# A change to a kernel

A Trainium2 kernel in raw Bass. Each change is traced through the code before it is run; then its result is given, and at the end why.

## The inputs

From the reference program:

~~~python
D_MODEL = 1024
BATCH = 1
SEQ = 512
DEPTH = 1
HEAD_DIM = 128
N_HEADS = D_MODEL // HEAD_DIM
GDN_HEADS = N_HEADS // 2
NSA_HEADS = N_HEADS - GDN_HEADS
GDN_WIDTH = GDN_HEADS * HEAD_DIM
NSA_WIDTH = NSA_HEADS * HEAD_DIM
GDN_CONV = 4
GDN_CHUNK = 64
CMP_BLOCK = 32
CMP_STRIDE = 16
SEL_BLOCK = 64
N_SELECT = 16
WINDOW = 512
Q_BLOCK = 128
D_FF = 2816
FFN_CONV = 3
N_GATES = 3
IN_SPLITS = (GDN_WIDTH, GDN_WIDTH, GDN_WIDTH, GDN_WIDTH, GDN_HEADS, GDN_HEADS,
             NSA_WIDTH, HEAD_DIM, HEAD_DIM, HEAD_DIM, HEAD_DIM, HEAD_DIM, HEAD_DIM,
             N_GATES * NSA_HEADS)
N_IN = 4 * GDN_WIDTH + 2 * GDN_HEADS + NSA_WIDTH + 6 * HEAD_DIM + N_GATES * NSA_HEADS
EPS = 1e-6
NEG_INF = -1e30
FORCE_BONUS = 1e4
CHUNK = 64
N_META = 16
META_PAD = (CHUNK - N_META % CHUNK) % CHUNK
RMS_EPS = 1e-6
GLA_HEADS = 4
GLA_DK = D_MODEL // 8
GLA_DV = D_MODEL // 4
GLA_GATE_RANK = 16
GLA_GATE_NORM = 16.0
GLA_QK = GLA_HEADS * GLA_DK
GLA_VW = GLA_HEADS * GLA_DV
def setup_inputs(seed=0):
    out = dict(first_inputs(seed))
    for name, value in second_inputs(seed + 1).items():
        if name != "x":
            out[name + "_2"] = value
    return out
def setup_inputs(seed=0):
    import zlib
    import numpy as np
    out = dict(_drawn_inputs(seed))
    spreads = {}
    factors = {'norm1_w': 4.274,
     'gdn_out_norm_w': 5.154,
     'nsa_q_norm_w': 8.0,
     'nsa_k_norm_cmp': 29.367,
     'nsa_k_norm_slc': 8.0,
     'nsa_k_norm_win': 8.0,
     'cmp_k_pos': 8.0,
     'cmp_v_pos': 61.259,
     'norm2_w': 3.692,
     'ffn_conv_b': 3.82,
     'gla_b_gate_2': 2.83,
     'gla_norm_w_2': 98.561,
     'ssd_d_2': 200.0,
     'ssd_norm_w_2': 182.304,
     'ln_final_w_2': 22.825,
     'ln_mix_w_2': 3.583,
     'ssd_conv_b_2': 32.753,
     'ln_ffn_w_2': 64.0}
    for name, (base, spread) in spreads.items():
        noise = np.random.default_rng([zlib.crc32(name.encode()), seed]).standard_normal(out[name].shape)
        drawn = base * np.exp(spread * noise) if base else spread * noise
        out[name] = __import__('jax').numpy.asarray(drawn.astype(out[name].dtype))
    for name, factor in factors.items():
        out[name] = (out[name] * factor).astype(out[name].dtype)
    return out
~~~

## The kernel

This version passes the check below. Parts that the changes do not touch are left out, as marked.

~~~python
import concourse.bass as bass
from concourse import mybir
from contextlib import ExitStack
F32 = mybir.dt.float32
R32 = mybir.dt.float32r
U32 = mybir.dt.uint32
ALU = mybir.AluOpType
ACT = mybir.ActivationFunctionType
AX = mybir.AxisListType
M, A_, S_ = ALU.mult, ALU.add, ALU.subtract
NEG = -1e30
EPS = 1e-6
class Mark:
    def __init__(self, name, sem, base):
        self.name, self.sem, self.base = name, sem, base
# ... lines 16 to 18 left out
    def wait_ge(self, mark, v):
        v += mark.base
        if v > self.met.get(mark.sem.name, 0):
            self.e.wait_ge(mark.sem, v)
            self.met[mark.sem.name] = v
    def then_inc(self, ins, mark):
        ins.then_inc(mark.sem, 1)
        self.sent[mark.name] = self.sent.get(mark.name, 0) + 1
        self.end = (mark, self.sent[mark.name])
    def settle(self):
        self.wait_ge(*self.end)
CHAINS = [
# ... lines 31 to 39 stand in the diff
    [("at_pv", 16), ("go_mm2", 8), ("ss_mm", 32)],
    [("g3_mm", 26), ("gsq_mm", 4), ("cb_mm", 4)],
    [("gall", 4), ("sg_mm", 16)],
    [("scv", 1), ("st_sq", 40)],
# ... lines 44 to 50 stand in the diff
    [("u_sr", 5), ("g1_sc", 5), ("go_hi", 4), ("gk_x", 4), ("pj_t", 16)],
    [("w1a", 10), ("g0_ex", 1), ("g2_sc", 5), ("go_c", 8), ("pj_tM", 4)],
# ... lines 53 to 66 stand in the diff
    [("dc_v", 3), ("g1_dv", 21), ("gk_c", 4), ("xd", 32)],
    [("g2_dv", 21), ("gkd", 4), ("yi", 16)],
    [("g3_dv", 21), ("gS0", 4), ("yp", 16)],
# ... lines 70 to 87 left out
def weave(*gens):
    gens = [[g, n, 0.0] for g, n in gens]
    while gens:
        for x in list(gens):
            x[2] += x[1]
            while x[2] >= 1:
                x[2] -= 1
                if next(x[0], 0) == 0:
                    gens.remove(x)
                    break
                yield
def together(*gens):
    for _ in weave(*gens):
# ... lines 101 to 108 left out
def ts(e, out, a, s1, op0, s2=None, op1=None):
    if op1 is None:
        return e.tensor_scalar(out, a, s1, None, op0)
    return e.tensor_scalar(out, a, s1, s2, op0, op1)
def stt(e, out, a, x, b, op0, op1):
    return e.scalar_tensor_tensor(out=out, in0=a, scalar=x, in1=b, op0=op0, op1=op1)
def bc(ap, n):
    a = ap.unsqueeze(2)
    return a.to_broadcast([a.shape[0], a.shape[1], n])
def rep(ap, n):
    a = ap.unsqueeze(1)
# ... lines 120 to 124 left out
CONST = {}
GT = 128
ND = 512 - GT
# ... lines 128 to 164 left out
def _plan():
# ... lines 166 to 185 left out
    want("ada", 9, 10, 2048, False)
    want("win1", 11, 12, 2048)
    want("ada", 10, 12, 2048, False)
    want("win1t", 0, 1, 2048)
    want("ada", 12, 24, 2048, False)
# ... lines 191 to 212 left out
def _build(nc, D, ctx):
    s = Sems(nc, ctx)
    def sb(name, shape, dt=F32, c=ctx):
        return c.enter_context(nc.sbuf_tensor(name, shape, dt))
    cst = sb("cst", [128, D["consts"].shape[1]])
    C = {k: cst[:, o:o + n] for k, (o, n) in CONST.items()}
# ... lines 219 to 239 left out
    ident = C["ident"]
    pm = bank[7]
    xd_ = nc.dram_tensor("x_spill", (128, 8, 512), F32).ap()
    gs_ = nc.dram_tensor("gate_spill", (128, 4, 512), F32).ap()
    yd_ = nc.dram_tensor("y_spill", (128, 8, 512), F32).ap()
    gg_ = nc.dram_tensor("gla_gates", (128, 16, 512), F32).ap()
# ... lines 246 to 252 stand in the diff
                sb(f"nr_{i}", [128, 4], F32, c))
    nb = {}
# ... lines 255 to 295 left out
    with ExitStack() as ar:
        x1 = sb("x1", [128, 8, 512], F32, ar)
        nb[1] = norm_bufs(1, ar)
        nb[2] = nb[1]
# ... lines 300 to 305 stand in the diff
        with ExitStack() as am:
            vt = sb("vt", [128, 4, 1024], F32, am)
# ... lines 308 to 311 left out
            msk = sb("msk", [128, 1024], U32, am)
# ... lines 313 to 322 left out
        with ExitStack() as a2:
            oh = sb("oh", [128, 8, 512], R32, a2)
            ol = sb("ol", [128, 8, 512], R32, a2)
# ... lines 326 to 376 left out
    gsel = sb("gsel", [128, 2, 128], U32)
    with ExitStack() as ar:
        s_ = sb("s_", [128, 16, 128], F32, ar)
        sr = sb("sr", [128, 256], F32, ar)
        top = sb("top", [128, 16, 16], F32, ar)
        tix = sb("tix", [128, 16, 16], U32, ar)
        sel = sb("sel", [128, 3, 128], F32, ar)
        red8 = sb("red8", [128, 2, 8], F32, ar)
        tops = [top, cols[:, 0:256].rearrange("p (n k) -> p n k", n=16), top, top]
        tixs = [tix, cst[:, 256:512].bitcast(U32).rearrange("p (n k) -> p n k", n=16), tix, tix]
        Ah = [sb(f"Ah{j}", [128, 4, 128], F32, ar) for j in range(2)]
        Bh = [sb(f"Bh{j}", [128, 4, 128], F32, ar) for j in range(2)]
        ub = [sb(f"ub{j}", [128, 1024], F32, ar) for j in range(2)]
# ... lines 390 to 395 stand in the diff
    best, pix, pa = by_h8(spare[:, 5, :]), by_h8(spare[:, 6, :].bitcast(U32)), by_h8(spare[:, 7, :].bitcast(U32))
    hT = hhu[:, :, 16:16 + GT]
# ... lines 398 to 404 stand in the diff
        pl = [sb(f"pl{j}", [128, 2, ND], R32, ar) for j in range(2)]
        with ExitStack() as a2:
# ... lines 407 to 410 left out
        fin = sb("fin", [128, 8, 512], F32, ar)
# ... lines 412 to 464 left out
    def end_sc(a):
        a.then_inc(a.e.activation(dots[:, 0:1], C["ones"][:, 0:1], ACT.Copy), s("sc_end"))
    def end_ve(v):
        v.then_inc(v.e.memset(dots[:, 1:2], 0.0), s("ve_end"))
    def arrive(line, k):
        line.wait_ge(s("sc_end"), k)
        line.wait_ge(s("ve_end"), k)
# ... lines 472 to 495 left out
    def dense(p, name, n0, n1, per, kt, rhs, ready, place, free, sem, v0, s0=0):
# ... lines 497 to 559 left out
    def norm_table(a):
        a.then_inc(a.e.activation(dots[:, 0:1], C["ones"][:, 0:1], ACT.Sqrt), s("sc"))
# ... lines 562 to 573 left out
    def norm_roots(a, i, src):
# ... lines 575 to 579 left out
        a.then_inc(a.e.activation(dots[:, 0:1], C["ones"][:, 0:1], ACT.Sqrt), s("sc"))
# ... lines 581 to 591 left out
    def norm_mean(v, i):
        nr = nb[i][2]
        v.wait_ge(s("st_mm"), 8 + i)
        v.then_inc(ts(v.e, nr[:, :], sum_bank(i)[:, 0:4], 1.0 / 1024, M, EPS, A_), s("ve"))
        v.settle()
        v.then_inc(v.e.reciprocal(nr[:, :], nr[:, :]), s("st_rc"))
    def norm_ve(v, i, src, wcol, shift=None, out=None):
# ... lines 599 to 608 left out
        for k in range(8):
            if out is not None:
                v.then_inc(stt(v.e, out[:, k, :], src[:, k, :], wcol[:, k:k + 1], bank[6][:, :], M, M), s("fin"))
# ... lines 612 to 614 left out
            v.then_inc(stt(v.e, nq[k % 3][:, :], src[:, k, :], wcol[:, k:k + 1], bank[6][:, :], M, M), s("nq"))
# ... lines 616 to 623 left out
    def ada_ve(v, i, k0, k1):
        v.wait_ge(s("scv"), 1)
        v.wait_ge(s(f"ring{SLOT['ada', i] % 4}"), 16 * (SLOT["ada", i] // 4 + 1))
        if i >= 19 and k0 == 0:
            v.wait_ge(s("ada"), ada_at[i - 3])
# ... lines 629 to 637 left out
    def ada_pe(p, i):
# ... lines 639 to 642 left out
        p.then_inc(ins, s("ada"))
# ... lines 644 to 661 left out
    def first_sc(a):
        a.e.dma_start(cols[:, :], D["cols"]).then_inc(s("cols").sem, 16)
        a.e.dma_start(cst[:, :], D["consts"]).then_inc(s("consts").sem, 16)
# ... lines 665 to 674 left out
    def first_ve(v):
# ... lines 676 to 681 left out
        v.wait_ge(s("ada"), 6)
# ... lines 683 to 686 left out
        v.then_inc(stt(v.e, scl[:, 0:8], modc[:, 8:16], 1.0, cc["norm1"], A_, M), s("mods"))
# ... lines 688 to 740 left out
    def units_mean(v, x):
# ... lines 742 to 745 left out
        v.then_inc(ts(v.e, ur[r, c], bank[7][r, c], f, M, EPS, A_), s("ve"))
        v.settle()
        v.then_inc(v.e.reciprocal(ur[r, c], ur[r, c]), s("u_rc"))
    def units_scale(v, x):
        for j in range(*UNITS[x]):
            src, _, fac = unit[j]
            v.wait_ge(s("u_all"), j + 1)
            v.then_inc(stt(v.e, src, src, fac, bank[4 + j % 3][:, 0:src.shape[1]], M, M), s("u_fin"))
# ... lines 754 to 772 left out
    def blocks_ve(v, c):
# ... lines 774 to 778 left out
        v.then_inc(v.e.tensor_tensor(blk[:, 0:16, :], src[:, :, 0:31], bc(pos[:, 0:16], 31), A_), s("ve"))
        v.then_inc(v.e.tensor_tensor(blk[:, 16:32, :], src[:, :, 1:32], bc(pos[:, 16:32], 31), A_), s("blk"))
# ... lines 781 to 784 left out
    def decay_pe(p):
# ... lines 786 to 788 left out
        p.then_inc(mm(p, bank[3][:, 0:16], [(C["upper"], g16)], check=False), s("dc_mm"))
        p.then_inc(mm(p, bank[3][:, 16:32], [(C["ones"], g16)], check=False), s("dc_mm"))
# ... lines 791 to 808 left out
    def decay_ve(v):
# ... lines 810 to 812 left out
        v.then_inc(ts(v.e, nA[:, :], nA[:, :], -1.0, M), s("ve"))
# ... lines 814 to 816 left out
        v.then_inc(stt(v.e, u, u, 0.0, sm["v"][:, :, :], ALU.max, A_), s("ve"))
# ... lines 818 to 841 left out
    def meta_mean(v):
        v.wait_ge(s("me_mm"), 1)
        v.then_inc(ts(v.e, rst2[:, :], bank[7][:, 64:80], 1.0 / 1024, M, EPS, A_), s("ve"))
# ... lines 845 to 1079 left out
    def lane_sc(a, j):
# ... lines 1081 to 1088 left out
        for i, what in enumerate(LANE):
# ... lines 1090 to 1103 left out
            elif what == "X0":
                a.then_inc(a.e.activation(t["X"], ps, ACT.Copy), sc)
# ... lines 1106 to 1109 left out
    def lane_ve(v, j):
        t, dv = chunk(j), s(f"g{j}_dv")
        ps = quad(bank[j][:, :])
        tt = v.e.tensor_tensor
        AT, XT, Y, X = t["AT"][:, :, :], t["XT"][:, :, :], t["Y"][:, :, :], t["X"]
        for _ in range(j):
            yield
        for i, what in enumerate(LANE):
# ... lines 1118 to 1123 left out
            if what == "v":
                v.then_inc(tt(t["v"], ps, bc(sm["beta"][:, j, :], 128), M), dv)
            elif what == "beta":
                v.then_inc(tt(AT, ps, Y, M), dv)
                v.then_inc(tt(Y, Y, rep(C["upper"], 4), M), s("ve"))
# ... lines 1129 to 1131 left out
            elif what == "qk":
# ... lines 1133 to 1135 left out
                v.then_inc(tt(XT, AT, rep(C["lvl0"], 4), M), s("ve"))
                v.settle()
                v.then_inc(tt(XT, rep(ident, 4), XT, S_), s(f"g{j}_rd"))
            elif what[0] == "Y":
                v.then_inc(tt(Y, ps, rep(C["lvl" + what[1]], 4), M), dv)
            elif what[0:2] == "XT":
                v.then_inc(tt(XT, XT, ps, S_), dv)
            else:
                v.then_inc(tt(X, X, ps, S_), dv)
# ... lines 1145 to 1216 left out
    def chain_ve(v):
        tt = v.e.tensor_tensor
        for n, step in enumerate(CHAIN):
# ... lines 1220 to 1222 left out
            for mt in range(4):
# ... lines 1224 to 1239 left out
                if n == at:
                    r = gor[:, mt, :]
                    v.wait_ge(s("go_mm"), mt + 1)
                    v.then_inc(ts(v.e, r, bank[3][:, 0:4], 1 / 128, M, EPS, A_), s("ve"))
                    v.settle()
                    v.then_inc(v.e.reciprocal(r, r), s("go_rc"))
                if n == CHAIN_AT["all", mt]:
                    v.wait_ge(s("go_all"), mt + 1)
                    v.wait_ge(s("gzl"), 16)
                    v.then_inc(stt(v.e, t["out"], t["out"], cc["gdnn"], quad(bank[3][:, :]), M, M), s("ve"))
# ... lines 1250 to 1342 left out
    def attn_ve(v):
# ... lines 1344 to 1348 left out
        for n in range(51):
            if n < 48:
                ps, s4 = bank[4 + n % 2], st[:, n % 8, :]
                v.wait_ge(s("at_s"), n + 1)
                v.then_inc(v.e.tensor_reduce(s4[:, 0:1], ps[:, 0:span_of(n)], AX.X, ALU.max), s("ve"))
                v.settle()
                v.then_inc(ts(v.e, s4[:, 1:2], s4[:, 0:1], -1e25, ALU.max, -SCL, M), s("at_mx"))
            if 1 <= n < 49:
# ... lines 1357 to 1360 left out
                v.then_inc(ts(v.e, s4[:, 3:4], s4[:, 2:3], 1e-30, ALU.max, gates[:, mt, 3 * h + br:3 * h + br + 1], M),
# ... lines 1362 to 1386 left out
    def mixer_ve(v):
# ... lines 1388 to 1391 left out
        v.wait_ge(s("ada"), ada_at[23])
        v.then_inc(v.e.tensor_tensor(modc[:, 16:48], pm[:, 16:48], cc["adab"][:, 16:48], A_), s("ve"))
        v.settle()
        v.then_inc(stt(v.e, scl[:, 8:16], modc[:, 32:40], 1.0, cc["norm2"], A_, M), s("ve"))
# ... lines 1396 to 1468 left out
    def res_ve(v, z, n, gate, sem):
        v.wait_ge(s("ff"), z + 1)
        v.then_inc(stt(v.e, x1[:, n, :], bank[z % 6][:, :], modc[:, gate + n:gate + n + 1], x1[:, n, :], M, A_), sem)
    def ffn_ve(v):
        arrive(v, 3)
# ... lines 1474 to 1482 left out
        for half in range(2):
            for n in range(22):
# ... lines 1485 to 1489 left out
                v.then_inc(ts(v.e, c[:, :], ps[:, :], w[:, 2:3], M, w[:, 3:4], A_), s("ve"))
                v.settle()
                v.then_inc(stt(v.e, c[:, 1:512], ps[:, 0:511], w[:, 1:2], c[:, 1:512], M, A_), s("ve"))
                v.settle()
                v.then_inc(stt(v.e, c[:, 2:512], ps[:, 0:510], w[:, 0:1], c[:, 2:512], M, A_), s("fc"))
# ... lines 1495 to 1502 left out
            for n in range(8):
                res_ve(v, 8 + 30 * half + 22 + n, n, 40, s("rd"))
                if half:
                    norm_add(v, 2, n - 1)
                if half and n == 7:
# ... lines 1508 to 1513 stand in the diff
        for i in range(4):
            w = tiles(take(p, "qk2", i), 2, 8)
# ... lines 1516 to 1538 left out
        def decays():
            p.wait_ge(s("g2w"), 16)
            for h in range(4):
                p.wait_ge(*((s("glo"), 2) if h < 2 else (s("G"), h - 1)))
                p.then_inc(mm(p, bank[4 + h % 2][:, :], [(g2w[:, 128 * h:128 * h + 128], glo[:, 16:528])]), s("G_mm"))
# ... lines 1544 to 1546 left out
            p.then_inc(ins, s("G_mm"))
        for i in range(4):
# ... lines 1549 to 1563 left out
            p.then_inc(mm3(p, bank[6 + i % 2][:, 0:256], [(mk(k), w(k)) for k in range(8)]), s("vm_mm"))
            gone("v2", i, s("vm_mm"), i + 1)
    def gla_in_sc(a):
        arrive(a, 4)
# ... lines 1568 to 1589 left out
    def gla_in_ve(v):
# ... lines 1591 to 1597 left out
                v.then_inc(v.e.tensor_copy(km[:, n - 4, :], ps[:, 0:16]), s("ve"))
# ... lines 1599 to 1608 left out
        for h in range(4):
            v.wait_ge(s("G_mm"), h + 1)
            v.then_inc(ts(v.e, G[:, h, :], bank[4 + h % 2][:, :], cc["bgate"][:, h:h + 1], A_), s("G"))
        v.wait_ge(s("G_mm"), 5)
# ... lines 1613 to 1616 left out
        for i in range(4):
            v.wait_ge(s("vm_mm"), i + 1)
# ... lines 1619 to 1640 left out
    def logs_ve(v):
        parts = ((lt, flat(G[:, :, :])), (ltm, flat(Gm[:, :, :])))
        v.wait_ge(s("gln"), 2)
        for l, z in parts:
            v.then_inc(stt(v.e, l, z, 0.0, l, ALU.min, S_), s("ve"))
        v.settle()
        for l, z in parts:
            v.then_inc(ts(v.e, l, l, 1 / 16, M), s("ve"))
        v.settle()
        for h in range(4):
            v.then_inc(v.e.tensor_tensor_scan(G[:, h, :], C["notfirst"], lt[:, 512 * h:512 * h + 512], 0.0, M, A_),
# ... lines 1652 to 1657 left out
    def gprep_sc(a, h):
        a.wait_ge(s("gcum"), 1)
        if h:
            a.wait_ge(s("gkd_mm"), h)
# ... lines 1662 to 1671 left out
    def gprep_ve(v, h):
        tt = v.e.tensor_tensor
# ... lines 1674 to 1684 left out
        v.then_inc(tt(kn, kh, eN, M), s("gkn"))
        v.then_inc(v.e.tensor_copy(glg[h % 2][:, :].unsqueeze(2), by8(eG)[:, :, 63:64]), s("ve"))
# ... lines 1687 to 1690 left out
        v.then_inc(ts(v.e, kdm[:, :], Gm[:, h, :], Gm[:, h, 15:16], S_, -1.0, M), s("gk_d"))
# ... lines 1692 to 1700 left out
    def gscan_pe(p):
# ... lines 1702 to 1721 left out
        for h in range(5):
# ... lines 1723 to 1733 left out
            if here:
# ... lines 1735 to 1739 left out
                p.then_inc(ins, s("gkd_mm"))
# ... lines 1741 to 1748 left out
            if here:
                qe = E[f"qe{h % 2}"]
                p.wait_ge(s("gkn"), h + 1)
# ... lines 1752 to 1821 left out
    def gscan_ve(v):
        def scan(h, c2):
            v.wait_ge(s("gS_mm"), 4 * h + c2 + 1)
            for c in range(2 * c2, min(2 * c2 + 2, 7)):
                v.settle()
                v.then_inc(stt(v.e, Sg[:, c + 1, :], Sg[:, c, :], glg[h % 2][:, c:c + 1],
                               bank[c2 % 2][:, 256 * (c % 2):256 * (c % 2) + 256], M, A_), s("gS"))
        v.wait_ge(s("msk"), 16)
        for h in range(5):
# ... lines 1831 to 1835 left out
            if here:
                v.wait_ge(s("gkd_mm"), h + 1)
                v.then_inc(ts(v.e, kdt[:, 0, :], bank[2][:, :], C["col01"][:, 0:1], M), s("ve"))
                v.then_inc(ts(v.e, kdt[:, 1, :], bank[2][:, :], C["col01"][:, 1:2], M), s("gkd"))
# ... lines 1840 to 1860 left out
            if h:
# ... lines 1862 to 1864 left out
                v.then_inc(ts(v.e, glr[:, :], bank[5][:, 0:4], 1 / 256, M, EPS, A_), s("ve"))
# ... lines 1866 to 1887 left out
        for k in range(9):
# ... lines 1889 to 1893 left out
            if k:
                v.wait_ge(s("oh"), k)
                v.then_inc(v.e.tensor_tensor(ol[:, k - 1, :], oT[:, k - 1, :], oh[:, k - 1, :].bitcast(F32), S_), s("ol"))
# ... lines 1897 to 1975 left out
    def project_pe(p, T):
# ... lines 1977 to 1984 left out
        if T == 6:
            p.wait_ge(s("up"), 8)
            p.wait_ge(s("dt_av"), 1)
            p.then_inc(mm(p, bank[3][:, 0:160], [(C["cum64"], flat(av[:, :, :]))], check=False), s("dt_c"))
            p.then_inc(mm(p, bank[3][:, 160:320], [(C["same64"], flat(av[:, :, :]))], start=False, check=False), s("dt_c"))
# ... lines 1990 to 2131 left out
    def project_ve(v, T):
        tt = v.e.tensor_tensor
        decays_ve(v, T)
        g, i = T // 20, T % 20
        if T < 80 and 3 <= i <= 13 and i % 2:
# ... lines 2137 to 2145 left out
            elif n >= 2:
                v.wait_ge(s("t_mm"), 4 * g + n - 1)
            elif g:
                v.wait_ge(s("t_mm"), 4 * g + n - 1)
            v.then_inc(ts(v.e, o, r[:, 3:531], w[:, 3:4], M, w[:, 4:5], A_), s("ve"))
            for d in (1, 2, 3):
                v.settle()
                v.then_inc(stt(v.e, o, r[:, 3 - d:531 - d], w[:, 3 - d:4 - d], o, M, A_), s("ve") if d < 3 else s("cv2"))
# ... lines 2154 to 2158 left out
        if 20 <= T <= 80 and i == 0:
            v.wait_ge(s("cb_mm"), g)
            v.then_inc(tt(sets[(g - 1) % 2]["cb"][:, :, :], quad(bank[2][:, :]), rep(C["same64"], 4), M), s("pj_cb"))
    def decays_ve(v, T):
        tt = v.e.tensor_tensor
# ... lines 2164 to 2173 left out
        if T == 4:
            v.wait_ge(s("dt_x"), 2)
            v.then_inc(stt(v.e, dtt[:, :, :], dtt[:, :, :], 0.0, x, ALU.max, A_), s("ve"))
            v.then_inc(ts(v.e, eac[:, 1, :], eac[:, 0, :], -1.0, M), s("ve"))
# ... lines 2178 to 2181 left out
            v.then_inc(ts(v.e, a2[:, :, 0:32], av[:, 0:4, :], C["col01"][:, 0:1], M), s("ve"))
            v.then_inc(ts(v.e, a2[:, :, 32:64], av[:, 0:4, :], C["col01"][:, 1:2], M), s("dt_av"))
        if T == 7:
            v.wait_ge(s("dt_c"), 2)
            v.then_inc(v.e.tensor_copy(flat(ac[:, :, :]), bank[3][:, 0:160]), s("ve"))
            v.settle()
            v.then_inc(ts(v.e, nac[:, :, :], ac[:, 0:4, :], -1.0, M), s("ve"))
            v.then_inc(tt(dtx, bank[3][:, 160:320], flat(ac[:, :, :]), S_), s("dt_v"))
        if T == 10:
# ... lines 2191 to 2194 left out
            v.then_inc(ts(v.e, t8[:, :, 0, :], x[:, 0:4, :], C["col01"][:, 0:1], M), s("ve"))
            v.then_inc(ts(v.e, t8[:, :, 1, :], x[:, 0:4, :], C["col01"][:, 1:2], M), s("ve"))
            v.then_inc(v.e.tensor_copy(te[:, 8, :], x[:, 4, :]), s("ve"))
    def scan_pe(p, t, o):
# ... lines 2199 to 2245 left out
        elif j == 3 and o in ((8, 12) if g < 3 else (8,)):
# ... lines 2247 to 2249 left out
            for n in range(4) if g == 3 else (0, 1) if o == 8 else (2, 3):
                if n >= 2 and g < 3:
                    p.wait_ge(s("yl"), 4 * g + n - 1)
                if n >= 2 and g == 3:
                    p.wait_ge(s("gbs"), 5 + n)
# ... lines 2255 to 2295 left out
    def scan_ve(v, t, o):
# ... lines 2297 to 2299 left out
        tt = v.e.tensor_tensor
        def add(c):
# ... lines 2302 to 2305 left out
            v.then_inc(tt(by_h(s1), by_h(s0), bc(eal[:, c, hs], 64), M), s("ve"))
# ... lines 2307 to 2309 left out
        def weigh(c):
            if 8 * g + c >= 1:
                v.wait_ge(s("ss_mm"), 8 * g + c)
            v.then_inc(tt(by_h(xe[(c + 1) % 2][:, :]), by_h(xsg[:, j, :]), bc(te[:, c, hs], 64), M), s("xe"))
        if o == -3 and j == 0:
# ... lines 2315 to 2318 left out
            v.then_inc(tt(by_h(xe[0][0:16, :]), by_h(xsm), bc(te[0:16, 8, hs], 64), M), s("xe"))
# ... lines 2320 to 2331 left out
        elif o == 2:
            v.then_inc(tt(by_h(xd[:, :]), by_h(xsg[:, j, :]), bc(dtt[:, j, hs], 64), M), s("ve"))
# ... lines 2334 to 2337 left out
        elif o == 3:
            v.wait_ge(s("pi_mm"), 8 * g + 2 * j + 2)
            v.then_inc(tt(by_h(yt[:, :]), by_h(bank[6][:, :]), bc(eac[:, j, hs], 64), M), s("yi"))
            if t:
                v.wait_ge(s("msq"), t)
            v.then_inc(tt(by_h(zt[:, :]), by_h(xsg[:, j, :]), bc(cc["dsk"][:, hs], 64), M), s("ve"))
# ... lines 2344 to 2354 left out
        elif o == 6 and j == 3:
            v.wait_ge(s("msq"), t + 1)
            m = ms[:, 16 + 4 * g:20 + 4 * g]
            v.then_inc(ts(v.e, m, ms[:, 4 * g:4 * g + 4], 1 / 512, M, EPS, A_), s("ve"))
            v.settle()
            v.then_inc(v.e.reciprocal(m, m), s("mrc"))
        elif o == 7 and j == 3:
# ... lines 2362 to 2364 left out
            v.then_inc(tt(dg[:, :, :], rep(ident, 4), bc(ms[:, 32 + 4 * g:36 + 4 * g], 128), M), s("dgd"))
        elif j == 3 and fin_at(g, o):
            for n in fin_at(g, o):
                y = fin_place(g, n)
                v.wait_ge(s("yo"), 4 * g + n + 1)
                v.then_inc(stt(v.e, y[:, 1, :], fin_bank(g, n)[:, :], cc["ssdn"][:, 4 * g + n:4 * g + n + 1],
# ... lines 2371 to 2406 left out
    def out2_pe(p):
# ... lines 2408 to 2424 left out
        for k0, k1 in ((0, 7), (7, 8)):
            for n in range(2):
                for k in range(k0, k1):
                    p.wait_ge(s("ml"), k + 1)
# ... lines 2429 to 2434 left out
    def out2_sc(a):
        for i in range(6):
            next_high(a, "upssd", i)
        for n in range(8):
            a.wait_ge(s("gm"), n + 1)
            a.then_inc(a.e.activation(hh[:, n, 16:528], mt[n % 3][:, :], ACT.Copy), s("mh"))
# ... lines 2441 to 2455 left out
    def out2_ve(v):
        tt = v.e.tensor_tensor
        for i in range(6):
            next_low(v, "upssd", i)
        def lower(n):
            v.wait_ge(s("mh"), n + 1)
            v.then_inc(tt(hl[:, n, 16:528], mt[n % 3][:, :], hh[:, n, 16:528].bitcast(F32), S_), s("ml"))
# ... lines 2463 to 2534 left out
    def score_ve(v):
        arrive(v, 8)
# ... lines 2537 to 2550 left out
    def top_sc(a, j):
        w3 = sel[:, 2, :].rearrange("p (h k) -> p h k", h=8)
# ... lines 2553 to 2555 left out
        a.then_inc(a.e.activation(w3, w3, ACT.Exp), s("wex"))
        yield
    def top_ve(v, j):
        tt = v.e.tensor_tensor
        top, tix = tops[j], tixs[j]
        if j >= EARLY:
# ... lines 2562 to 2564 left out
            for n in range(16):
                top16(v, top[:, n, :], tix[:, n, :], s_[:, n, :], sr[:, 0:128])
# ... lines 2567 to 2570 left out
        pairs = top[:, :, :].rearrange("p (h c) k -> p h c k", c=2)
        v.then_inc(tt(cand[:, :, :].rearrange("p h (a b) -> p h a b", a=16),
                      pairs[:, :, 0, :].unsqueeze(3).to_broadcast([128, 8, 16, 16]),
                      pairs[:, :, 1, :].unsqueeze(2).to_broadcast([128, 8, 16, 16]), A_), s("ve"))
        v.settle()
        v.then_inc(v.e.tensor_copy(top[:, :, :], tix[:, :, :]), s("ve"))
        yield
        for h in range(8):
            top16(v, best[:, h, :], pix[:, h, :], cand[:, h, :], sr[:, :])
            yield
            yield
        for x, (op, by) in enumerate(((ALU.logical_shift_right, 4), (ALU.bitwise_and, 15))):
            v.settle()
            v.then_inc(ts(v.e, pa[:, :, :], pix[:, :, :], by, op), s("ve"))
            v.settle()
            v.then_inc(v.e.tensor_copy(paf[:, x, :], flat(pa[:, :, :])), s("ve"))
        yield
        for c in range(2):
            v.settle()
            places = eq[:, :, :].rearrange("p h (k a) -> p (h k) a", a=16)
            v.then_inc(tt(places, bc(paf[:, c, :], 16), rep(C["iota"][:, 0:16], 128), ALU.is_equal), s("ve"))
            yield
            yield
            v.settle()
            e4 = eq[:, :, :].rearrange("p h (k a) -> p h k a", k=16)
# ... lines 2596 to 2603 stand in the diff
            yield
            yield
        w3 = sel[:, 2, :].rearrange("p (h k) -> p h k", h=8)
        v.then_inc(tt(w3, best[:, :, :], best[:, :, 0:1].to_broadcast([128, 8, 16]), S_), s("wdf"))
        v.wait_ge(s("wex"), j + 1)
        v.then_inc(v.e.tensor_reduce(red8[:, 0, :], w3, AX.X, A_), s("ve"))
# ... lines 2610 to 2616 stand in the diff
            v.then_inc(v.e.tensor_copy(gsel[:, 1, :].bitcast(F32), sel[:, 2, :]), s("gsel"))
        yield
    def top_sy(y, j):
        if j >= EARLY:
            y.wait_ge(s("seld"), 2 * j)
            y.wait_ge(s(f"ssp{j % 2}"), 16)
# ... lines 2623 to 2638 stand in the diff
        yield
        yield
        yield
        for t, q in quads(j):
            if t >= 3:
                p.wait_ge(s("stg"), t - 2)
            p.wait_ge(s("ab"), t + 1)
# ... lines 2646 to 2648 left out
            p.then_inc(ins, s("ab_mm"))
            yield
            yield
        yield
# ... lines 2653 to 2659 stand in the diff
            b, place = t // 16, stage[t // 16 % 2]
            if b >= 2:
                a.wait_ge(s(f"wst{b % 2}"), 64 * (b // 2))
            a.wait_ge(s("ab_mm"), t + 1)
            a.then_inc(a.e.activation(place[:, :, 4 * (q % 16):4 * (q % 16) + 4].rearrange("p j t -> p t j"),
                                      quad(bank[5 + t % 3][:, :]), ACT.Copy), s("stg"))
            yield
            yield
        yield
# ... lines 2669 to 2677 stand in the diff
            if t >= 2:
                v.wait_ge(s("ab_mm"), t - 1)
            v.e.tensor_tensor(Bh[t % 2][:, :, :], rep(C["iota"], 4), bc(ijw[:, 1, 4 * q:4 * q + 4], 128), ALU.is_equal)
            yield
            for z in range(4):
                k = 4 * q + z
                ins = v.e.tensor_scalar(Ah[t % 2][:, z, :], C["iota"], ijw[:, 0, k:k + 1], ijw[:, 2, k:k + 1],
                                        ALU.is_equal, M)
            v.then_inc(ins, s("ab"))
# ... lines 2687 to 2689 left out
    def spill(y, b, z):
        y.wait_ge(s("stg"), 16 * b + 16)
        y.e.dma_start(wd_[b, 16 * z:16 * z + 16].rearrange("s i x t -> i s (x t)"),
                      stage[b % 2][:, 32 * z:32 * z + 32, :].rearrange("p (s x) t -> p s (x t)", x=2)
                      ).then_inc(s(f"wst{b % 2}").sem, 16)
# ... lines 2695 to 2717 stand in the diff
        for _ in range(8):
            yield
    def rows_idle(n0, n1):
        for _ in range(n0, n1):
            yield
# ... lines 2723 to 2729 stand in the diff
            gather_ve(v, n)
            yield
    def choose_pe(p):
        yield from choose(turn_pe(p), top_idle, lambda j: hot_pe(p, j), rows_idle, start_pe(p))
    def choose_sc(a):
        yield from choose(turn_sc(a), lambda j: top_sc(a, j), lambda j: hot_sc(a, j), rows_idle, start_sc(a))
    def choose_ve(v):
        yield from choose(turn_idle(), lambda j: top_ve(v, j), lambda j: hot_ve(v, j), lambda m, n: rows_ve(v, m, n),
                          start_ve(v))
    def choose_sy(y):
        yield from choose(turn_idle(), lambda j: top_sy(y, j), lambda j: hot_sy(y, j), lambda m, n: rows_sy(y, m, n),
                          start_sy(y))
    def u_pe(p):
        for t in range(128):
# ... lines 2744 to 2747 left out
            mm3(p, bank[t % 4][:, 0:ND], [(w(t % 2, k), hkd(k)) for k in range(4)], stop=False)
            yield
            p.then_inc(mm3(p, bank[t % 4][:, 0:ND], [(w(t % 2, k), hkd(k)) for k in range(4, 8)], start=False), s("u_t"))
# ... lines 2751 to 2753 left out
    def u_sc(a):
        for t in range(128):
# ... lines 2756 to 2761 left out
            a.then_inc(a.e.activation(gst[t % 2][:, :], bank[t % 4][:, 0:ND], ACT.Gelu_apprx_tanh), s("ge_u"))
# ... lines 2763 to 2770 left out
    def u_sy(y):
        for t in range(128):
            if t % 2 == 0:
                loads(y, "u", t // 2, t // 2 + 1)
            yield
# ... lines 2776 to 2782 stand in the diff
        a.wait_ge(s("ssp0"), 16)
        together((u_sc(a), 1), (choose_sc(a), CHOOSE))
# ... lines 2785 to 2795 stand in the diff
        else:
            y.wait_ge(s("pl"), i - 2)
            for b in range(2):
                y.wait_ge(s(f"gst{b}"), 16 * (i + 1))
# ... lines 2800 to 2808 stand in the diff
    def upper(a, i):
        a.wait_ge(s("gw"), i + 1)
        if i >= 2:
            a.wait_ge(s("v_mm"), i - 1)
        a.then_inc(a.e.activation(ph[i % 2][:, :, :], gv[i % 3][:, :, :], ACT.Copy), s("ph"))
    def lower(v, i):
        v.wait_ge(s("ph"), i + 1)
        v.then_inc(v.e.tensor_tensor(pl[i % 2][:, :, :], gv[i % 3][:, :, :], ph[i % 2][:, :, :].bitcast(F32), S_), s("pl"))
    def turn_pe(p):
        p.wait_ge(s("sco"), 14)
        for x in range(2):
            for k in range(4 * x, 4 * x + 4):
                for n_, h_ in enumerate((hh, hl)):
                    ins = p.e.matmul(bank[4 + x][:, 128 * (k % 4):128 * (k % 4) + 128], h_[:, k, 16:16 + GT].bitcast(F32),
                                     ident, start=k % 4 == 0 and n_ == 0, stop=True, skip_group_check=True)
            p.then_inc(ins, s("hT_mm"))
        yield from turn_idle()
# ... lines 2826 to 2833 left out
    RT, RU = ROWS[-2:]
    def ub_of(n):
        return n % 2 if n < RT else (2, 3, 4, 5, 0, 1)[(n - RT) % 6]
    def gather_po(g):
        g.wait_ge(s("gsel"), 2)
        for n in range(256):
            if n == RT:
                g.wait_ge(s("wst0"), WST[0])
# ... lines 2842 to 2844 left out
                g.wait_ge(s("gd"), n - 5)
            b = ub_of(n)
# ... lines 2847 to 2852 stand in the diff
        u = ub[b][:, :]
        if n == 0:
# ... lines 2855 to 2866 left out
        if m == 0:
            v.then_inc(ts(v.e, acc[:, :], u, gwt[:, 0:1], M), s("gd"))
        else:
            v.wait_ge(s("gd"), n)
            v.then_inc(stt(v.e, acc[:, :], u, gwt[:, m:m + 1], acc[:, :], M, A_), s("gd"))
# ... lines 2872 to 2887 left out
    def start_pe(p):
        yield from start_idle()
    def start_sc(a):
        for _ in range(6):
            yield
        a.wait_ge(s("wst0"), WST[0])
        upper(a, 0)
        yield
    def start_ve(v):
# ... lines 2897 to 2899 left out
        weigh(v, 1)
        yield
# ... lines 2902 to 2908 stand in the diff
            for d in range(8):
                if i == 0 and d >= 4:
# ... lines 2911 to 2915 left out
                if i == 62:
                    p.wait_ge(s("gd"), 256)
                    ins = mm(p, vbank[d][:, 0:GT], [(acc[:, 128 * d:128 * d + 128], ident)], start=False, check=False)
# ... lines 2919 to 2936 left out
    def v_ve(v):
# ... lines 2938 to 2952 left out
        norm_ve(v, 4, x3, cc["lnfin"], out=fin)
    def v_sy(y):
# ... lines 2955 to 2961 left out
        for d in range(8):
            y.wait_ge(s("fin"), d + 1)
            y.e.dma_start(D["out"][:, d, :], fin[:, d, :]).then_inc(s("out").sem, 16)
# ... lines 2965 to 3001 left out
    def sync(e):
# ... lines 3003 to 3061 left out
        y.wait_ge(s("cv2"), 24)
# ... lines 3063 to 3070 left out
        arrive(y, 7)
# ... lines 3072 to 3092 left out
        for j in (2, 3):
            y.e.dma_start(sd_[j], flat(sall[:, IN_SALL[j], :, :])).then_inc(s(f"ssp{j % 2}").sem, 16)
        together((u_sy(y), 1), (choose_sy(y), CHOOSE))
# ... lines 3096 to 3101 stand in the diff
        block.gpsimd(pool)
        block.tensor(tensor)
        block.scalar(scalar)
        block.vector(vector)
        block.sync(sync)
def _layout(I):
# ... lines 3108 to 3124 left out
    o["ada"] = tmj(g["ada_w"], 256)
# ... lines 3126 to 3191 left out
def kernel(**inputs):
# ... lines 3193 to 3198 left out
    D = {}
    for name, a in arrays.items():
        D[name] = nc.dram_tensor("in_" + name, a.shape, _mybir.dt.from_np(a.dtype), kind="ExternalInput").ap()
    D["out"] = nc.dram_tensor("out_0", (128, 8, 512), _mybir.dt.float32, kind="ExternalOutput").ap()
# ... lines 3203 to 3206 left out
~~~

## The check

Each version is built for the chip and then run in the instruction-level simulator with its race detector on. The run must end, and the outputs must be finite and agree with the reference within bounds. A version can fail by a data race, a semaphore race, a deadlock, NaN or inf, wrong values, a read of memory that it has not written, or a refusal by the build. The simulator fills memory that was never written with NaN and refuses most reads of bytes that still belong to an earlier tile.

## Change 1, to the kernel above

~~~diff
--- before.py
+++ after.py
@@ -31,9 +31,9 @@
     [("ada_w", 2), ("w1", 24), ("at_s", 48), ("kV_mm", 3), ("ff", 68), ("qk_mm", 12), ("glo_mm", 2), ("vt_mm", 16),
      ("gk_t", 4), ("up_mm", 8), ("dt_mm", 1), ("x_mm", 48), ("gb_mm", 8), ("usk", 12), ("us", 8), ("w2", 8),
      ("wq_mm", 16), ("u_t", 128), ("v_mm", 63), ("vd", 8)],
-    [("ada", 22), ("G_mm", 5), ("vm_mm", 4), ("gkd_mm", 4), ("t_mm", 16), ("ijw_mm", 3)],
+    [("ada", 22), ("G_mm", 5), ("vm_mm", 4), ("gkd_mm", 4), ("t_mm", 16), ("ijw_mm", 2)],
     [("cmp_h", 4), ("tm_mm", 5), ("g0_mm", 26), ("co_mm", 4), ("gS0_mm", 4), ("dt_c", 2), ("dt_e", 1), ("z_mm", 32),
-     ("ab_mm", 96)],
+     ("ab_mm", 64)],
     [("u_mm", 15), ("at_t", 48), ("go_mm", 4), ("gat_mm", 4), ("tM_mm", 4)],
     [("u_all", 15), ("g1_mm", 26), ("wS_mm", 3), ("ga_mm", 16), ("tB_mm", 4)],
     [("me_mm", 1), ("cmp2", 2), ("dc_mm", 2), ("g2_mm", 26), ("go_all", 4), ("gS_mm", 16), ("tBm_mm", 4)],
@@ -44,7 +44,7 @@
     [("hi", 32), ("sco", 16), ("ge_u", 128)],
     [("sc_end", 9), ("wex", 4), ("ph", 64)],
     [("cvs", 12), ("dc_a", 4), ("at_ex", 48), ("c_o", 4), ("fs", 22), ("qk_a", 4), ("vt", 16), ("ga", 16), ("pj_x",
-     48), ("gbs", 8), ("mh", 8), ("stg", 96)],
+     48), ("gbs", 8), ("mh", 8), ("stg", 64)],
     [("hid", 2), ("me_a", 2), ("g0_sc", 5), ("go_sq", 4), ("fhi", 22), ("gln", 2), ("ge", 8), ("oh", 8), ("dt_x",
      3), ("pj_z", 32)],
     [("me_sq", 1), ("u_sq", 15), ("at_pt", 48), ("go_rt", 4), ("ge_x", 4), ("cv2s", 24)],
@@ -53,14 +53,14 @@
     [("at_hi", 16), ("gsq", 8), ("pj_tB", 4)],
     [("g1_ex", 1), ("g3_sc", 5), ("grt", 4), ("pj_tBm", 4)],
     [("g2_ex", 1), ("g3_ex", 1), ("sga", 16)],
-    [("ve", 1216), ("fin", 8)],
+    [("ve", 1219), ("fin", 8)],
     [("ada_sum", 22), ("go_rc", 4), ("r1", 8), ("fc", 44), ("qk_v", 8), ("glo", 2), ("G", 5), ("vm", 4), ("om", 8), ("up", 8), ("raw0", 2), ("dt_v", 2), ("ctm", 8), ("gm", 8), ("r2", 8), ("pq", 16), ("seld", 8),
      ("gw", 64), ("fr", 8)],
     [("mods", 1), ("nq", 32), ("wdf", 4), ("pl", 64)],
     [("h", 32), ("wsel", 4)],
-    [("ve_end", 9), ("ijw", 3)],
+    [("ve_end", 9), ("ijw", 2)],
     [("w1v", 2), ("blk", 2), ("u_rc", 5), ("at_mx", 48), ("state", 3), ("go_lo", 4), ("fg", 22), ("gcum", 1),
-     ("gkn", 4), ("ol", 8), ("cv2", 24), ("ml", 8), ("ab", 96)],
+     ("gkn", 4), ("ol", 8), ("cv2", 24), ("ml", 8), ("ab", 64)],
     [("cv", 12), ("tm", 5), ("at_p", 48), ("c_vn", 3), ("flo", 22), ("ge_d", 4), ("dt_av", 1), ("xe", 32)],
     [("u_fin", 15), ("at_lo", 16), ("go_m", 4), ("rd", 16), ("gk_d", 4), ("ss", 32)],
     [("me_v", 2), ("kc", 2), ("me_h", 1), ("g0_dv", 21), ("ge_n", 4), ("pj_cb", 4)],
@@ -246,7 +246,8 @@
     ys_ = nc.dram_tensor("ssd_spill", (12, 128, 2, 512), F32).ap()
     sd_ = nc.dram_tensor("score_spill", (4, 128, 2048), F32).ap()
     gd_ = nc.dram_tensor("gelu_spill", (64, 128, 2, ND), F32).ap()
-    wd_ = nc.dram_tensor("weight_spill", (6, 64, 128, 2, 64), F32).ap()
+    wd_ = nc.dram_tensor("weight_spill", (4, 64, 128, 2, 64), F32).ap()
+    sw_ = nc.dram_tensor("weight_scatter", (64, 2, 128, 128), F32).ap()
     def norm_bufs(i, c):
         return ([sb(f"nt{j}_{i}", [128, 512], F32, c) for j in range(2)],
                 [sb(f"nq{j}_{i}", [128, 512], F32, c) for j in range(3)],
@@ -300,6 +301,7 @@
         ffh = sb("ffh", [128, 11, 512], R32, ar)
         ffl = sb("ffl", [128, 11, 512], R32, ar)
         fcv = [sb(f"fcv{j}", [128, 512], F32, ar) for j in range(6)]
+        zeros = sb("zeros", [128, 2048], F32, ar)
     with ExitStack() as ar:
         oT = sb("oT", [128, 8, 512], F32, ar)
         qk = sb("qk", [128, 8, 512], F32, ar)
@@ -390,6 +392,8 @@
         stage = [sb(f"stage{j}", [128, 128, 64], F32, ar) for j in range(2)]
         gst = [sb(f"gst{j}", [128, ND], F32, ar) for j in range(2)]
         dot = sb("dot", [128, 128], F32, ar)
+        stok = sb("stok", [128, 4], F32, ar)
+    sidx, swt = cst[:, 256:384].bitcast(U32), cst[:, 384:512]
     by_h8 = lambda ap: ap.rearrange("p (h k) -> p h k", h=8)
     spare = hlu[:, :, 16:16 + GT]
     ijw, paf = spare[:, 0:3, :], spare[:, 3:5, :]
@@ -398,7 +402,8 @@
     cand = eq = s_[:, :, :].rearrange("p (h x) k -> p h (x k)", h=8)
     with ExitStack() as ar:
         gv = [sb(f"gv{j}", [128, 2, ND], F32, ar) for j in range(3)]
-        wv = [sb(f"wv{j}", [128, 6, 2, 64], F32, ar) for j in range(3)]
+        wv = [sb(f"wv{j}", [128, 4, 2, 64], F32, ar) for j in range(3)]
+        ws = [sb(f"ws{j}", [128, 2, 128], F32, ar) for j in range(3)]
         sb("past_choice", [128, 656], F32, ar)
         sb("ub_kept", [128, 2048], F32, ar)
         ph = [sb(f"ph{j}", [128, 2, ND], R32, ar) for j in range(2)]
@@ -1508,6 +1513,7 @@
                     norm_mean(v, 2)
                 next_low(v, "wdn", 8 * half + n)
         norm_ve(v, 2, x1, cc["lnmix"])
+        v.wait_ge(s("zw"), 128)
         end_ve(v)
     def gla_in_pe(p):
         p.wait_ge(s("me_h"), 1)
@@ -2596,8 +2602,8 @@
             v.then_inc(tt(e4, e4, pairs[:, :, c, :].unsqueeze(2).to_broadcast([128, 8, 16, 16]), M), s("ve"))
             yield
             yield
-            if j >= 2 and c == 0:
-                v.wait_ge(s("ijw_mm"), j - 1)
+            if j == 3 and c == 0:
+                v.wait_ge(s("ijw_mm"), 1)
             v.settle()
             v.then_inc(v.e.tensor_reduce(sel[:, c, :], eq[:, :, :].rearrange("p h (k a) -> p (h k) a", a=16), AX.X, A_),
                        s("seld"))
@@ -2610,7 +2616,13 @@
         v.settle()
         v.then_inc(v.e.reciprocal(red8[:, 1, :], red8[:, 0, :]), s("ve"))
         v.settle()
-        v.then_inc(tt(w3, w3, bc(red8[:, 1, :], 16), M), s("wsel"))
+        if j == 1:
+            v.then_inc(tt(swt.rearrange("p (h k) -> p h k", h=8), w3, bc(red8[:, 1, :], 16), M), s("wsel"))
+            v.then_inc(stt(v.e, sel[:, 0, :], sel[:, 1, :], 128.0, sel[:, 0, :], M, A_), s("ve"))
+            v.settle()
+            v.then_inc(ts(v.e, sidx, sel[:, 0, :], 128.0, M, stok[:, 0:1], A_), s("scr"))
+        else:
+            v.then_inc(tt(w3, w3, bc(red8[:, 1, :], 16), M), s("wsel"))
         if j == 0:
             v.then_inc(stt(v.e, gsel[:, 0, :], sel[:, 0, :], 128.0, sel[:, 1, :], M, A_), s("gsel"))
             v.wait_ge(s("wsel"), 1)
@@ -2623,16 +2635,38 @@
             y.e.dma_start(s_[:, :, :], sd_[j].rearrange("p (a b) -> p a b", a=16)).then_inc(s("sload").sem, 16)
         yield from top_idle(j)
     def quads(j):
-        return [(32 * j + q - 32, q) for q in range(32)]
-    WST = 192, 192
+        return [(32 * j + q - 64, q) for q in range(32)]
+    WST = 128, 128
+    def scatter_ve(v):
+        v.then_inc(v.e.tensor_tensor(sr[:, 0:128], ident, C["iota"], M), s("ve"))
+        v.settle()
+        v.then_inc(v.e.tensor_reduce(stok[:, 0:1], sr[:, 0:128], AX.X, A_), s("ve"))
+        v.settle()
+    def cleared_po(g):
+        arrive(g, 3)
+        g.then_inc(g.e.memset(zeros[:, :], 0.0), s("zr"))
+        g.wait_ge(s("zr"), 1)
+        flat_w = sw_.rearrange("i x b t -> (i x b t)").rearrange("(p n f) -> p n f", p=128, f=2048)
+        for n in range(8):
+            g.e.dma_start(flat_w[:, n, :], zeros[:, :]).then_inc(s("zw").sem, 16)
+    def scatter_po(g, k):
+        cells = sw_.rearrange("i x b t -> (i x b t)").unsqueeze(1)
+        if k == 0:
+            g.wait_ge(s("zw"), 128)
+            g.wait_ge(s("wsel"), 2)
+            g.wait_ge(s("scr"), 1)
+        if k and k % 16 == 0:
+            g.wait_ge(s("scat"), 16 * k)
+        g.e.indirect_dma_start(cells, bass.IndirectOffsetOnAxis(sidx[:, k:k + 1], 0), swt[:, k:k + 1],
+                               None, compute_op=ALU.add).then_inc(s("scat").sem, 16)
     def hot_pe(p, j):
         yield
         yield
         p.wait_ge(s("wsel"), j + 1)
-        if j == 1:
+        if j == 2:
             p.wait_ge(s("hT"), 2)
         else:
-            p.wait_ge(s("ijw"), j - 1)
+            p.wait_ge(s("ijw"), 1)
         for c in range(3):
             ins = tr(p, bank[4][:, 128 * c:128 * c + 128], sel[:, c, :])
         p.then_inc(ins, s("ijw_mm"))
@@ -2653,7 +2687,7 @@
     def hot_sc(a, j):
         for _ in range(5):
             yield
-        if j == 1:
+        if j == 2:
             a.wait_ge(s("ssp0"), 16)
             a.wait_ge(s("ssp1"), 16)
         for t, q in quads(j):
@@ -2669,9 +2703,9 @@
     def hot_ve(v, j):
         for _ in range(3):
             yield
-        v.wait_ge(s("ijw_mm"), j)
-        if j >= 2:
-            v.wait_ge(s("ab"), 32 * j - 32)
+        v.wait_ge(s("ijw_mm"), j - 1)
+        if j == 3:
+            v.wait_ge(s("ab"), 32)
         v.then_inc(v.e.tensor_copy(ijw, bank[4][:, 0:384].rearrange("p (c k) -> p c k", c=3)), s("ijw"))
         v.settle()
         for t, q in quads(j):
@@ -2695,23 +2729,23 @@
     def hot_sy(y, j):
         for z in range(4):
             yield
-            if j > 1:
-                spill(y, 2 * j - 3, z)
+            if j == 3:
+                spill(y, 1, z)
         yield
         for q in range(32):
             yield
             yield
             if 16 <= q < 20:
-                spill(y, 2 * j - 2, q - 16)
-        yield
-    ROWS = 0, 6, 26, 46, 66, 80
+                spill(y, 2 * j - 4, q - 16)
+        yield
+    ROWS = 0, 6, 22, 46, 70, 88
     def choose(turn, top, hot, rows, start):
         yield from turn
         yield from top(0)
         yield from weave((top(1), 1), (rows(ROWS[0], ROWS[1]), 0.2))
-        yield from weave((hot(1), 1), (top(2), 0.7), (rows(ROWS[1], ROWS[2]), 0.28))
-        yield from weave((hot(2), 1), (top(3), 0.7), (rows(ROWS[2], ROWS[3]), 0.28))
-        yield from weave((hot(3), 1), (rows(ROWS[3], ROWS[4]), 0.28))
+        yield from weave((top(2), 1), (rows(ROWS[1], ROWS[2]), 0.33))
+        yield from weave((hot(2), 1), (top(3), 0.7), (rows(ROWS[2], ROWS[3]), 0.33))
+        yield from weave((hot(3), 1), (rows(ROWS[3], ROWS[4]), 0.33))
         yield from rows(ROWS[4], ROWS[5])
         yield from start
     def turn_idle():
@@ -2723,7 +2757,7 @@
     def rows_sy(y, n0, n1):
         for n in range(n0, n1):
             if n0 == ROWS[-2] and n - n0 < 4:
-                spill(y, 5, n - n0)
+                spill(y, 3, n - n0)
             yield
     def rows_ve(v, n0, n1):
         for n in range(n0, n1):
@@ -2776,7 +2810,7 @@
             y.wait_ge(s("ge_u"), t + 1)
             y.e.dma_start(gd_[t // 2][:, t % 2, :], gst[t % 2][:, :]).then_inc(s(f"gst{t % 2}").sem, 16)
             yield
-    CHOOSE = 1.95
+    CHOOSE = 1.68
     def experts_pe(p):
         together((u_pe(p), 1), (choose_pe(p), CHOOSE))
     def experts_sc(a):
@@ -2785,11 +2819,13 @@
     def experts_ve(v):
         arrive(v, 9)
         next_low(v, "u", 0)
+        scatter_ve(v)
         together((u_ve(v), 1), (choose_ve(v), CHOOSE))
     vbank = [bank[(4 + d) % 8] for d in range(8)]
     def fetch(y, i):
         if i < 3:
-            y.wait_ge(s("ab_mm"), 96)
+            y.wait_ge(s("ab_mm"), 64)
+            y.wait_ge(s("scat"), 2048)
             for b in range(2):
                 y.wait_ge(s(f"gst{b}"), 16 * (i + 1))
                 y.wait_ge(s(f"wst{b}"), WST[b])
@@ -2800,9 +2836,12 @@
         y.e.dma_start(gv[i % 3][:, :, :], gd_[i]).then_inc(s(f"gv{i % 3}").sem, 16)
         y.e.dma_start(wv[i % 3][:, :, :, :].rearrange("p b x t -> p b (x t)"),
                       wd_[:, i].rearrange("b i x t -> i b (x t)")).then_inc(s(f"gv{i % 3}").sem, 16)
+        y.e.dma_start(ws[i % 3][:, :, :], sw_[i].rearrange("x b t -> b x t")).then_inc(s(f"gv{i % 3}").sem, 16)
     def weigh(v, i):
-        v.wait_ge(s(f"gv{i % 3}"), 32 * (i // 3 + 1))
-        g4 = gv[i % 3][:, :, :].rearrange("p x (b t) -> p x b t", b=6)
+        v.wait_ge(s(f"gv{i % 3}"), 48 * (i // 3 + 1))
+        g3 = gv[i % 3][:, :, 0:128]
+        v.e.tensor_tensor(g3, g3, ws[i % 3][:, :, :], M)
+        g4 = gv[i % 3][:, :, 128:ND].rearrange("p x (b t) -> p x b t", b=4)
         for x in range(2):
             ins = v.e.tensor_tensor(g4[:, x], g4[:, x], wv[i % 3][:, :, x, :], M)
         v.then_inc(ins, s("gw"))
@@ -2847,6 +2886,9 @@
             g.e.indirect_dma_start(ub[b][:, :], None, D["urow" if n < 128 else "vrow"],
                                    bass.IndirectOffsetOnAxis(gsel[:, 0, n % 128:n % 128 + 1], 0)
                                    ).then_inc(s(f"ub{b}").sem, 16)
+            if n >= 4:
+                for k in range(3 * n - 12, min(3 * n - 9, 128)):
+                    scatter_po(g, k)
     GATHER_AT = [range(RU + (256 - RU) * i // 60, RU + (256 - RU) * (i + 1) // 60) if i < 60 else () for i in range(64)]
     def gather_ve(v, n):
         b, m = ub_of(n), n % 128
@@ -2902,7 +2944,7 @@
         lower(v, 0)
         yield
     def v_pe(p):
-        p.wait_ge(s("stg"), 96)
+        p.wait_ge(s("stg"), 64)
         for i in range(64):
             h_, l_ = take(p, "v", i)
             p.wait_ge(s("pl"), i + 1)
@@ -3096,6 +3138,7 @@
         v_sy(y)
     def pool(e):
         g = Line(e)
+        cleared_po(g)
         gprep_po(g)
         gather_po(g)
     with nc.Block() as block:
~~~

### Trace

1. Hunks in order.
 - CHAINS: `ijw_mm` 3→2, `ab_mm`, `stg` and `ab` 96→64, `ijw` 3→2, `ve` 1216→1219.
 - DRAM: `wd_` goes from 6 to 4 blocks; new `sw_` (64,2,128,128).
 - SBUF: new `zeros` [128,2048] and `stok` [128,4]; `sidx` and `swt` are views of `cst[:,256:512]`; `wv` shrinks to 4 blocks; new `ws` ×3.
 - `ffn_ve`: waits for `zw` 128 before `end_ve`.
 - `top_ve`: the `ijw_mm` guard moves to j==3; at j==1, `swt` and `sidx` are written, with `wsel` and new `scr`.
 - `quads`, `WST`, `hot_*`, `spill` and `ROWS` are renumbered; `hot(1)` is gone.
 - New `scatter_ve`, `cleared_po`, `scatter_po`.
 - `fetch` and `weigh`: third DMA per slot, 48 per round, `scat` 2048.
 - `gather_po`: scatters from n=4 on. `v_pe`: `stg` 64. `pool`: `cleared_po` first.

2. Chain counts. `scatter_ve` adds two `ve` and the j==1 branch one: 1216+3=1219. Quads run for j=2 (t=0..31) and j=3 (t=32..63), giving 64 each for `ab`, `ab_mm`, `stg`, and 2 for `ijw`. `wsel` still has 4. These close.

3. Spills. `hot_sy(2)` sends `spill(y, 0, ..)`, `hot_sy(3)` sends blocks 1 and 2, and `rows_sy` sends block 3. Each stage half gets 2 blocks × 4 × 16 = 128, matching `WST = 128, 128`. Reuse at t=32 waits for `wst0` 64, which is block 0 in full. Closed.

4. `hot_pe(3)` waits for `ijw` 1 before overwriting bank 4; `hot_ve(2)` produces it from `ijw_mm` 1. `hot_ve(3)` waits for `ab` 32, the last of j=2. `top_ve(3)` waits for `ijw_mm` 1 before rewriting `sel`, which `hot_pe(2)` transposed. At j=2 only the vector engine had read `sel` for j=1. Closed.

5. Does `sidx`/`swt` destroy a live `tix`? For j=1 `tixs[1]` is the same 256 columns, but `tensor_copy(top[:, :, :], tix[:, :, :])` moves them out before the heads run, and later reads go through `pairs`, a view of `top`. Closed.

6. Index arithmetic: (sel1·128+sel0)·128+token is at most 2097151, below 2^24, so fp32 is exact. `sw_` is "i x b t", so sel1 is the tile and sel0 the partition. That agrees with `Ah` from `ijw` row 0 and stage's "p j t" naming; the matmul itself is left out. `stok` is the row sum of `ident` times `iota`, which is the partition number if `iota` counts from 0.

7. Duplicates. The Trainium skill's DMA page says indices within one scatter must be unique and that overlapping accumulates lose additions. Each DMA has one column k, and the token in the index separates the partitions. Two heads of one token may pick the same expert; `if k and k % 16 == 0: g.wait_ge(s("scat"), 16 * k)` separates the heads, and within a head the 16 picks differ. At each wait exactly k DMAs have been issued, so the full count means all of them have landed. Closed on actual addresses.

8. Clearing. 2097152 cells = 128·8·2048, and 8 DMAs give `zw` 128. Pool waits for end 3, and `ffn_ve` holds the fourth end until `zw` 128; Pool needs nothing from that end, so there is no cycle. The SBUF total with `zeros` cannot be formed from the printed lines.

9. `ws` slots. gv+wv+ws is 9216+6144+3072=18432 bytes, the former total, so later offsets stay. `fetch` for i<3 waits for `ab_mm` 64 and `scat` 2048; later ones wait for `pl` i-2, after `weigh(i-3)`. 48 per round matches three DMAs. Closed.

10. Scatter cadence. n=4 issues k=0..2, n=5 issues 3..5, and n=46 issues 126 and 127: all 128. At k=0 Pool executes `g.wait_ge(s("wsel"), 2)` and `g.wait_ge(s("scr"), 1)`. This sits after gather 4 and before gather 5 on Pool. Both increments come from the end of `top_ve(1)`. Is the vector engine sure to reach them without row 5?

11. Vector order there is `weave((top(1), 1), (rows(ROWS[0], ROWS[1]), 0.2))` with ROWS 0, 6. In `weave`, each round adds 1 to top's credit and 0.2 to rows'. Rows' credit goes 0.2, 0.4, 0.6000000000000001, 0.8, 1.0, then back to 0.0. So rows advance in rounds 5, 10, 15, 20, 25 and 30. `rows_ve` calls `gather_ve(v, n)` before its yield, so row n=5 is emitted in round 30.

12. Yields in `top_ve(1)` before the `wsel` line:
 - after the copy of `tix`: 1.
 - eight heads, two each: 16, total 17.
 - after the shift/and loop: 18.
 - each c: two after `places`, two after the `e4` product, two after `seld`. That is 6, twice: total 30.
 Resumption 31 therefore runs `wdf`, the `swt` write with `wsel`, and the `sidx` write with `scr`. Yields in the left-out head of the function could only make this later. Round 30 ends at the thirtieth yield at most, and rows then emit `gather_ve(5)`. Hence `gather_ve(5)` stands ahead of `wsel` 2 and `scr` 1 in the vector program.

13. Could `gather_ve(5)` run without gather 5? It uses `u = ub[b][:, :]` with b = 5 % 2 = 1, which Pool fills at n=5, the third fill of ub1. Its wait line is among the left-out lines, but the row it consumes comes only from that DMA, whose completion is counted on `ub1`. The vector engine then stands at the `ub1` wait. Pool stands at `wsel` 2, after gather 4. The vector engine issues in order, so the `wsel` write behind the wait is never reached.

14. Could another engine break the cycle? Only `top_ve` increments `wsel` and `scr`, and only `gather_po` issues gather 5. Earlier rows are fine: 0..4 are issued before the first scatter, and row 4 is consumed in round 25. Row 5 is the single row of the first group caught behind the scatter wait. The outer `together` interleaves `u_ve` steps but does not reorder steps inside `choose_ve`. The cycle is closed on every schedule.

15. Remaining places: `start_ve` and `v_pe` counts (48, `stg` 64) agree with steps 2 and 9. Weights and indices look sound, so no wrong value stands out. The certain fault is the cycle vector → gather 5 → Pool's scatter wait → vector's `wsel` 2 and `scr` 1. Less certain are the unseen space total and how the race detector views unordered scatters of one head. The forecast is a hang early in the expert choice.

Verdict before the run: it deadlocks (chance of passing: 6 in 100).

### Result

The version deadlocked.

~~~text
DeadlockException: Deadlock detected!
simulate(): machine quiescent with 13 timeline(s) still parked — deadlock:
  Core 0: DVE waits for PL, PL waits for DVE.
  Core 0: DVE is stuck at I-25458 (TensorScalarPtr, kernel.py:2901): ub1 (Sem141) is 32 and must be >= 48. PL I-106 (DMACopy, kernel.py:2886) would add 16, but comes 8 instructions after I-93, where PL is stuck; 63 more instructions would add to it.
  Core 0: PL is stuck at I-93 (EventSemaphore, just before kernel.py:2660): h (Sem123) is 33 and must be >= 34. DVE I-25465 (TensorTensor, kernel.py:2620) would add 1, but comes 4 instructions after I-25458, where DVE is stuck; 2 more instructions would add to it.
  Core 0: PE is stuck at I-12334 (EventSemaphore, just before kernel.py
~~~

## Trying a fix

Steps 10 to 14 found it: DVE's `ub1` at 32 of 48 is row 5's buffer, and PL's `h` at 33 of 34 is `wsel` 2, held behind that row. Scatters must start after gather 5, the last before the top_ve(1) weave closes.

~~~diff
--- before.py
+++ after.py
@@ -2887,6 +2887,6 @@
                                    bass.IndirectOffsetOnAxis(gsel[:, 0, n % 128:n % 128 + 1], 0)
                                    ).then_inc(s(f"ub{b}").sem, 16)
-            if n >= 4:
-                for k in range(3 * n - 12, min(3 * n - 9, 128)):
+            if n >= 5:
+                for k in range(3 * n - 15, min(3 * n - 12, 128)):
                     scatter_po(g, k)
     GATHER_AT = [range(RU + (256 - RU) * i // 60, RU + (256 - RU) * (i + 1) // 60) if i < 60 else () for i in range(64)]
~~~

Gather 5 now precedes the `wsel` and `scr` waits, and rows from 6 on follow the end of `top_ve(1)`, so the vector engine reaches both increments. Scatters k=0..127 run at n=5..47, before RT = 70, with `scat` still 2048 and no size changed. The remaining risk is what the deadlock hid: the detector's view of up to 16 scatters in flight on `sw_`, the index layout, and left-out lines around the reused buffers. Chance of passing: 77 in 100.

The patched version passed the check.

The run confirms that all 128 scatters, spread over n = 5..47, end in time and leave the outputs within bounds; the detector and the index layout raise nothing. The patched version was not run on a chip. The patch cures the cycle and adds no wait. Each group of three scatters is issued one gather later than in the change: the first three follow gather 5. The row share 0.2 in `choose` is another place to mend; no run tested it.

## Why change 1 failed

The deciding rule, from code and message, is that a wait holds everything behind it in its queue, so a gather that the producer of the awaited count must first consume has to be issued ahead of that wait. The kernel before the change had the same weave but no scatter in Pool's queue, and so no such wait between gathers 4 and 5. The Trainium skill's hang page names unsatisfiable semaphore waits as a cause of hangs, so a chip would likely hang too.

The trace in hindsight. Steps 10 to 14 decided it: they hold, and the run of the patched version agrees with them.

Step 4 is false in "only the vector engine had read `sel` for j=1": `top_sc` also reads and writes `sel[:, 2, :]` with `ACT.Exp`, ordered by `v.wait_ge(s("wex"), j + 1)`. The conclusion stands.

Step 13 rested on a left-out wait in `gather_ve`, which the message confirms. Step 12 holds whatever the left-out head of `top_ve` contains, since further yields only delay the `wsel` write.

Step 15's open doubts, space and the scatters of one head, are settled for the check by the patched version, which keeps both.

To carry over. When a new wait is put into a queue that also issues loads, find the producer of the awaited semaphore and count, in the woven order, whether that producer's engine must first consume a load issued behind the wait.
